# Issuing the tensor engine's full-width three-term products as two 256-column halves in the paired, plain and down-projection paths

A Trainium2 kernel in raw Bass, reviewed for correctness before it was run.

## The reference

~~~python
import math
import jax, jax.numpy as jnp
from jax import lax
import numpy as np
D_MODEL = 1024
BATCH = 1
SEQ = 512
DEPTH = 1
D_MIX = D_MODEL
D_POOL = D_MIX // 2
POOL_WINDOWS = (2, 4, 8, 16)
N_POOL_GROUPS = len(POOL_WINDOWS)
POOL_GROUP = D_POOL // N_POOL_GROUPS
D_GMLP = D_MIX - D_POOL
N_GMLP_HEADS = 8
GMLP_HEAD = D_GMLP // N_GMLP_HEADS
CHUNK = 128
D_FF = 2816
N_SUB = 3
N_MOD = 3
EPS = 1e-6
HALF_STEP = 0.5
kernel_name = "hybrid_pool_gmlp_macaron_adaln"
def rms_norm(x, g):
    xf = x.astype(jnp.float32)
    r = lax.rsqrt(jnp.mean(xf * xf, axis=-1, keepdims=True) + EPS)
    return (xf * r).astype(x.dtype) * g
def layer_norm(x, g, b):
    xf = x.astype(jnp.float32)
    mu = jnp.mean(xf, axis=-1, keepdims=True)
    var = jnp.mean(jnp.square(xf - mu), axis=-1, keepdims=True)
    return ((xf - mu) * lax.rsqrt(var + EPS)).astype(x.dtype) * g + b
def modulate(h, shift, scale):
    return h * (1.0 + scale[:, None, :]) + shift[:, None, :]
def swiglu(h, w_in, w_out):
    gu = h @ w_in
    g, u = jnp.split(gu, 2, axis=-1)
    return (jax.nn.silu(g) * u) @ w_out
def causal_multiscale_pool(xp, w_pool, pool_scale):
    B, S, _ = xp.shape
    xg = xp.reshape(B, S, N_POOL_GROUPS, POOL_GROUP)
    xf = xg.astype(jnp.float32)
    cs = jnp.cumsum(xf, axis=1)
    pos = jnp.arange(S, dtype=jnp.int32)
    outs = []
    for i, w in enumerate(POOL_WINDOWS):
        c_i = cs[:, :, i]
        c_prev = jnp.pad(c_i[:, :-w], ((0, 0), (w, 0), (0, 0)))
        cnt = jnp.minimum(pos + 1, w).astype(jnp.float32)[None, :, None]
        outs.append((c_i - c_prev) / cnt - xf[:, :, i])
    pooled = jnp.stack(outs, axis=2).astype(xp.dtype)
    mixed = jnp.einsum('bsgc,gcd->bsgd', pooled, w_pool)
    return mixed.reshape(B, S, D_POOL) * pool_scale
def chunked_spatial_gating(zb, ln_g, ln_b, w_spatial, b_spatial):
    B, S, _ = zb.shape
    z = jax.nn.gelu(zb)
    u, v = jnp.split(z, 2, axis=-1)
    v = layer_norm(v, ln_g, ln_b)
    vc = v.reshape(B, S // CHUNK, CHUNK, N_GMLP_HEADS, GMLP_HEAD)
    mask = jnp.tril(jnp.ones((CHUNK, CHUNK), dtype=bool))
    ws = jnp.where(mask[None], w_spatial, jnp.zeros((), w_spatial.dtype))
    sv = jnp.einsum('hts,bnshc->bnthc', ws, vc)
    sv = sv + jnp.transpose(b_spatial)[None, None, :, :, None]
    return u * sv.reshape(B, S, D_GMLP)
def setup_inputs(seed: int = 0) -> dict:
    key = jax.random.key(seed)
    ks = jax.random.split(key, 24)
    f32 = jnp.float32
    L, D = DEPTH, D_MODEL
    def nrm(k, shape, fan_in):
        return jax.random.normal(k, shape, f32) * (fan_in ** -0.5)
    def gain(k, shape):
        return 1.0 + 0.05 * jax.random.normal(k, shape, f32)
    return {
        "x": jax.random.normal(ks[0], (BATCH, SEQ, D), f32),
        "c": jax.random.normal(ks[1], (BATCH, D), f32),
        "w_ada": nrm(ks[2], (L, D, N_SUB * N_MOD * D), D),
        "b_ada": 0.02 * jax.random.normal(ks[3], (L, N_SUB * N_MOD * D), f32),
        "norm_ffn1_g": gain(ks[4], (L, D)),
        "ffn1_w_in": nrm(ks[5], (L, D, 2 * D_FF), D),
        "ffn1_w_out": nrm(ks[6], (L, D_FF, D), D_FF),
        "norm_mix_g": gain(ks[7], (L, D)),
        "w_mix_in": nrm(ks[8], (L, D, D_POOL + 2 * D_GMLP), D),
        "w_pool": nrm(ks[9], (L, N_POOL_GROUPS, POOL_GROUP, POOL_GROUP), POOL_GROUP),
        "pool_scale": gain(ks[10], (L, D_POOL)),
        "gmlp_ln_g": gain(ks[11], (L, D_GMLP)),
        "gmlp_ln_b": 0.02 * jax.random.normal(ks[12], (L, D_GMLP), f32),
        "w_spatial": nrm(ks[13], (L, N_GMLP_HEADS, CHUNK, CHUNK), CHUNK),
        "b_spatial": gain(ks[14], (L, N_GMLP_HEADS, CHUNK)),
        "w_mix_out": nrm(ks[15], (L, D_MIX, D), D_MIX),
        "norm_ffn2_g": gain(ks[16], (L, D)),
        "ffn2_w_in": nrm(ks[17], (L, D, 2 * D_FF), D),
        "ffn2_w_out": nrm(ks[18], (L, D_FF, D), D_FF),
        "norm_final_g": gain(ks[19], (D,)),
    }
def reference(x, c, w_ada, b_ada, norm_ffn1_g, ffn1_w_in, ffn1_w_out,
              norm_mix_g, w_mix_in, w_pool, pool_scale, gmlp_ln_g, gmlp_ln_b,
              w_spatial, b_spatial, w_mix_out, norm_ffn2_g, ffn2_w_in, ffn2_w_out,
              norm_final_g):
    B = x.shape[0]
    c_act = jax.nn.silu(c)
    for l in range(DEPTH):
        mod = (c_act @ w_ada[l] + b_ada[l]).reshape(B, N_SUB, N_MOD, D_MODEL)
        h = modulate(rms_norm(x, norm_ffn1_g[l]), mod[:, 0, 0], mod[:, 0, 1])
        x = x + HALF_STEP * mod[:, 0, 2][:, None, :] * swiglu(h, ffn1_w_in[l], ffn1_w_out[l])
        h = modulate(rms_norm(x, norm_mix_g[l]), mod[:, 1, 0], mod[:, 1, 1])
        proj = h @ w_mix_in[l]
        xa = proj[..., :D_POOL]
        zb = proj[..., D_POOL:]
        ya = causal_multiscale_pool(xa, w_pool[l], pool_scale[l])
        yb = chunked_spatial_gating(zb, gmlp_ln_g[l], gmlp_ln_b[l], w_spatial[l], b_spatial[l])
        mix = jnp.concatenate([ya, yb], axis=-1) @ w_mix_out[l]
        x = x + mod[:, 1, 2][:, None, :] * mix
        h = modulate(rms_norm(x, norm_ffn2_g[l]), mod[:, 2, 0], mod[:, 2, 1])
        x = x + HALF_STEP * mod[:, 2, 2][:, None, :] * swiglu(h, ffn2_w_in[l], ffn2_w_out[l])
    return rms_norm(x, norm_final_g)
_drawn_inputs = setup_inputs
def setup_inputs(seed=0):
    import zlib
    import numpy as np
    out = dict(_drawn_inputs(seed))
    spreads = {}
    factors = {'norm_ffn1_g': 2.728,
     'pool_scale': 2.871,
     'gmlp_ln_g': 4.97,
     'gmlp_ln_b': 27.477,
     'b_spatial': 3.495,
     'norm_ffn2_g': 3.579}
    for name, (base, spread) in spreads.items():
        noise = np.random.default_rng([zlib.crc32(name.encode()), seed]).standard_normal(out[name].shape)
        drawn = base * np.exp(spread * noise) if base else spread * noise
        out[name] = __import__('jax').numpy.asarray(drawn.astype(out[name].dtype))
    for name, factor in factors.items():
        out[name] = (out[name] * factor).astype(out[name].dtype)
    return out
~~~

## The kernel before

This version passed the check below.

Parts that the change does not touch are left out, as marked.

~~~python
from contextlib import ExitStack
import concourse.bass as bass
from concourse import mybir
P = 128
F32 = mybir.dt.float32
F32R = mybir.dt.float32r
ALU = mybir.AluOpType
ACT = mybir.ActivationFunctionType
EPS = 1e-6
HALF_STEP = 0.5
POOL_WINDOWS = (2, 4, 8, 16)
PAD = max(POOL_WINDOWS)
def build_program(nc, x, c, w_ada, b_ada, norm_ffn1_g, ffn1_w_in, ffn1_w_out, norm_mix_g, w_mix_in,
                  w_pool, pool_scale, gmlp_ln_g, gmlp_ln_b, w_spatial, b_spatial, w_mix_out,
                  norm_ffn2_g, ffn2_w_in, ffn2_w_out, norm_final_g, out):
    T, D = x.shape[1], x.shape[2]
    F = ffn1_w_out.shape[1]
    HEADS = w_spatial.shape[1]
    HC = D // 2 // HEADS
    KD, KF, KH = D // P, F // P, D // 2 // P
    NT = T // P
    NMOD = w_ada.shape[2] // P
    TILES = 2 * KD
    FULL = TILES * P
    PLAIN = (8, 2)
    UP1 = 0
    MIXIN = UP1 + PLAIN[0]
    MIXOUT = MIXIN + 2 + KD // 2
    UP2 = MIXOUT + KD // 2
    UP_AT, P_AT = (UP1, UP2), (0, PLAIN[0])
    NORM_OF = (0, 2)
    assert T == 512 and KF % 2 == 0 and D == 1024 and HEADS * HC == D // 2 and HC == 64
    FIRST = 2 * KD
    X_EVEN, X_ODD = (6, 0, 2, 4), (7, 5, 1, 3)
    FIRST_BANK = (7, 5)
    UNIT = 4 * P
    UNITS = (NMOD - FIRST) // 4
    Q = 32
    LINKS = KD + 2
    KA = KD // 2
    NQ = P // Q
    TH = T // 2
    HALVES = (slice(0, TH), slice(TH, T))
    LAST_BANK = (5, 3)
    MIX_LAST = ((2, 3), (5, 6))
    SPREAD = {1: (4, 6), 2: (4, 2)}
    def steps_of(ks, half):
        return [(k, slice(0, T) if half is None else HALVES[half], half) for k in ks]
    STEPS = {0: steps_of(range(KD), None),
             1: steps_of(range(KD // 2), 0) + steps_of(range(KD // 2), 1) + steps_of(range(KD // 2, KD), None),
             2: steps_of(range(KD), 0) + steps_of(range(KD), 1)}
    SCALED = (0, 1, 3, 4)
    HSUM_AT = ((0, HALVES[0]), (0, HALVES[1]), (KD // 2, HALVES[1]), (KD // 2, HALVES[0]))
    HSUMS = (1, 1 + KD // 2, 1 + KD, 1 + KD + KD // 2)
    HALVED = (0, 1, 2, MIXIN + 1, UP2 + 1)
    GF = KF // 2
    BL = KD // 2 * P
    SW = 7 * BL
    DN = GF * P
    D1_AT = SW - DN
    NS = tuple(KF - p for p in PLAIN)
    N0 = tuple(GF - p for p in PLAIN)
    PIECES = ((0, 2), (2, 5), (5, 7))
    EARLY, EARLY_K = (2, 4), 2 * BL // P
# ... lines 65 to 68 left out
    UP_ITEMS = tuple({up_item(f, n) for n in range(NS[f])} for f in range(2))
# ... lines 70 to 75 left out
    ADA_PLAIN = {0: (0,), 1: (1, 2), 2: (3,), 3: (4,), 4: (5, 6), 5: (7,)}
    ADA_IN = ((0, 2, 4, 6, 20, 21, 22, 23), (1, 3, 5, 7))
    HOSTED = ({down_item(0, g, m): 8 + 7 * g + m for g in range(2) for m in range(7 - 2 * g)},
              {down_item(1, 0, m): 24 + m for m in range(4)})
    TAKES = ((0, 2), (2, 8), (8, 12), (12, 13), (13, 14))
# ... lines 81 to 85 left out
    LONG_LAG = {1: KD * KD, 2: KD + 2}
    H_AT = {0: 0, 1: KD, 2: KD + len(STEPS[1])}
    X_AT = {0: 0, 1: KD - 1, 2: 2 * KD - 3}
    SQ_AT = {0: 0, 1: KD, 2: 2 * KD - 1}
    LAST_AT = {0: 0, 1: 2, 2: 6}
    DONE_AT = {1: 0, 2: 2, 3: 5}
    LAST_SQ = {1: (1, 2), 2: (4, 6), 3: (7, 8)}
# ... lines 93 to 97 left out
    NV = at
    ctx = ExitStack()
    with ctx:
        def sb(name, shape, dt=F32, scope=ctx):
            return scope.enter_context(nc.sbuf_tensor(name, shape, dt))
        def sem(name):
            return ctx.enter_context(nc.semaphore(name))
# ... lines 105 to 170 left out
        ps = ctx.enter_context(nc.psum_tensor("ps", [P, 8, T], F32))
        SUM, MOD = 6, 7
        MOD_ODD = 5
# ... lines 174 to 326 left out
        def _(sp):
# ... lines 328 to 389 left out
            def host_free(f, i):
                if i - 2 in HOSTED[f]:
                    sp.wait_ge(ada_link, used(HOSTED[f][i - 2]))
            def sw_free(f, i, whole=True):
                if i < 2:
                    sp.wait_ge(lo_ready, UP_AT[f] + PLAIN[f] - 1 + i)
# ... lines 396 to 401 left out
            def load_up(f, n):
# ... lines 403 to 407 left out
                for j, h, side in ((4, 0, 1), (0, 0, 0), (1, 0, 1), (6, 1, 1), (3, 1, 0)):
                    sp.dma_start(to[:, j], w_two[f][:, h, :, side, cols]).then_inc(sw_full[f][s], 16)
            def load_down2(f, g, m):
                i = down_item(f, g, m)
# ... lines 412 to 476 left out
        def _(pool):
# ... lines 478 to 502 left out
            for g, w in enumerate(POOL_WINDOWS):
# ... lines 504 to 507 left out
                while d < w:
                    if g and n == 0:
                        pool.wait_ge(pooled_ready, g)
                    dst = window[:, n % 2]
                    ins = nc.gpsimd.tensor_tensor(dst[:, PAD:PAD + T], src[:, PAD:PAD + T],
                                                  src[:, PAD - d:PAD - d + T], ALU.add)
                    d *= 2
                    n += 1
                    src = dst
                    if d < w:
                        ins.then_inc(win_link, 1)
# ... lines 519 to 524 left out
        def _(act):
            def split_hi(number):
                raw, hi, lo = ring(number)
                act.wait_ge(raw_full[number % 2], number // 2 * 32 + 32)
                if number >= 2:
                    act.wait_ge(chunk_done, number - 1)
                nc.scalar.copy(hi, raw).then_inc(hi_ready, 1)
            def h_his(n, i0, i1):
                for i in range(i0, i1):
                    k, cols, half = STEPS[n][i]
                    act.wait_ge(scaled, H_AT[n] + i + 1)
                    src = xs[:, k, cols] if n != 1 else work[:, SCALED[i % 4], cols]
                    nc.scalar.activation(h_hi[:, k, cols], src, ACT.Identity,
                                         bias=mod_col(3 * n, k)).then_inc(h_hi_ready, 1)
            def root(n, half):
# ... lines 540 to 543 left out
            def split_hi_part(number, part):
                raw, hi, lo = ring(number)
                if number == 0:
                    act.wait_ge(raw_full[0] if part else lead_full, 32 if part else 16)
# ... lines 548 to 551 left out
                c = slice(part * FULL // 2, (part + 1) * FULL // 2)
                ins = nc.scalar.copy(hi[:, c], raw[:, c])
                ins.then_inc(hi_half if part == 0 else hi_ready, 1)
            def load_vec(name, v):
# ... lines 556 to 588 left out
            def square(m, n):
                act.wait_ge(x_new, X_AT[n] + m + 1)
                act.wait_ge(sq_added, SQ_AT[n] + m + 1)
                nc.scalar.activation(work[:, 0, :], xT[:, m, :], ACT.Square).then_inc(sq_ready, 1)
            def square_half(m, half, n, dst):
                cols = HALVES[half]
                act.wait_ge(last_new, n)
                nc.scalar.activation(work[:, dst, cols], xT[:, m, cols], ACT.Square).then_inc(last_sq, 1)
            def copy_out_half(half):
                act.wait_ge(out_T, KD + half)
# ... lines 599 to 616 left out
            def plain_hi(f, j):
                act.wait_ge(prod_ready, P_AT[f] + j + 1)
                nc.scalar.copy(b_hi[:, j, :], work[:, 1, :]).then_inc(a_hi_ready, 1)
            def hsum_split(f, r):
                act.wait_ge(hsum_ready[f], HSUMS[r])
                k0, cols = HSUM_AT[r]
                nc.scalar.activation(sums_hi[:, r], xs[:, k0:k0 + KA, cols], ACT.Copy,
                                     scale=-1.0 if r == 2 else 1.0).then_inc(hsum_hi[f], 1)
            def cast_up(f, n, c):
# ... lines 626 to 676 left out
            def product_hi(f, n):
                act.wait_ge(b_prod[f], 2 * n + 2)
                nc.scalar.copy(b_hi[:, (PLAIN[f] + n) % GF, :], work[:, 1, :]).then_inc(b_hi_ready[f], 1)
            def up_slot(f, n):
                chained = up_item(f, n) and up_item(f, n) - 1 in UP_ITEMS[f]
# ... lines 682 to 834 left out
        def _(dve):
            def split_lo(number):
                raw, hi, lo = ring(number)
                dve.wait_ge(hi_ready, number + 1)
                nc.vector.tensor_tensor(lo, raw, hi.bitcast(F32), ALU.subtract).then_inc(lo_ready, 1)
            def split_lo_part(number, part):
                raw, hi, lo = ring(number)
                if part:
                    dve.wait_ge(hi_ready, number + 1)
                else:
                    dve.wait_ge(hi_half, HALVED.index(number) + 1)
                c = slice(part * FULL // 2, (part + 1) * FULL // 2)
                ins = nc.vector.tensor_tensor(lo[:, c], raw[:, c], hi[:, c].bitcast(F32), ALU.subtract)
                ins.then_inc(lo_ready if part else lo_half, 1)
            def invert(n, r):
# ... lines 850 to 859 left out
            def scale_step(n, i):
                k, cols, half = STEPS[n][i]
                if i >= 4 and n == 1:
                    dve.wait_ge(h_ready, H_AT[n] + i - 3)
                dst, src = xs[:, k, cols] if n != 1 else work[:, SCALED[i % 4], cols], xT[:, k, cols]
                if n == 0:
                    r = ps[:, SUM, :]
                elif half is not None:
                    r = ps[:, SPREAD[n][half], 0:TH]
                else:
                    b0, b1 = SPREAD[n]
                    r = ps[:, b0:b1 + 1:b1 - b0, 0:TH]
                    dst, src = (v.rearrange("p (a t) -> p a t", a=2) for v in (dst, src))
                nc.vector.scalar_tensor_tensor(dst, src, gs[:, n, k:k + 1], r, ALU.mult, ALU.mult)\
                    .then_inc(scaled, 1)
            def lo_step(n, i):
                k, cols, half = STEPS[n][i]
                dve.wait_ge(h_hi_ready, H_AT[n] + i + 1)
                nc.vector.scalar_tensor_tensor(
                    h_lo[:, k, cols], xs[:, k, cols] if n != 1 else work[:, SCALED[i % 4], cols],
                    mod_col(3 * n, k),
                    h_hi[:, k, cols].bitcast(F32), ALU.add, ALU.subtract).then_inc(h_ready, 1)
            def norm(n, i0, i1):
                def last_lo(i):
# ... lines 884 to 933 left out
            def ada_hosted(f, i):
                full, count = host_full[f][i % 2], 16 * hosted_before(f, i)
                ada_steps(HOSTED[f][i], lambda q: host_view(i % 2)[:, q, :], lambda q: (full, count))
            def update(m, n_mm, bank, gate):
                dve.wait_ge(chunk_done, n_mm)
                nc.vector.scalar_tensor_tensor(xT[:, m, :], ps[:, bank, :], gate, xT[:, m, :],
                                               ALU.mult, ALU.add).then_inc(x_new, 1)
            def update_half(m, half, bank, gate):
                cols = HALVES[half]
                nc.vector.scalar_tensor_tensor(xT[:, m, cols], ps[:, bank, cols], gate, xT[:, m, cols],
                                               ALU.mult, ALU.add).then_inc(last_new, 1)
            def add_squares(sq_n):
# ... lines 946 to 954 left out
            def finish(half):
                cols, n = HALVES[half], LAST_AT[2] + half + 1
                dve.wait_ge(last_done, DONE_AT[3] + half + 1)
                update_half(KD - 1, half, LAST_BANK[half], half_gate[:, 1, KD - 1:KD])
                dve.wait_ge(last_new, n)
                dve.wait_ge(out_T, KD - 1)
                nc.vector.tensor_scalar(work[:, 2, cols], xT[:, KD - 1, cols], vec("gfin", KD - 1), None,
                                        ALU.mult).then_inc(yg_scaled, 1)
                t = half * NT // 2
                invert(6 + half, r_tok[:, t:t + NT // 2])
                dve.wait_ge(out_copied, KD + half)
                nc.vector.tensor_scalar(out_tok[:, t, :], out_tok[:, t, :], r_tok[:, t:t + 1], None, ALU.mult)\
                    .then_inc(y_out_dve, 1)
            lo_half_cols, hi_half_cols = HALVES
            def hsum_1(f):
                nc.vector.tensor_tensor(xs[:, 0:KA, lo_half_cols], xs[:, 0:KA, lo_half_cols],
# ... lines 971 to 989 left out
            def hsum_rest(f, r):
                dve.wait_ge(hsum_hi[f], r + 1)
                k0, cols = HSUM_AT[r]
                if r == 2:
                    nc.vector.scalar_tensor_tensor(sums_lo[:, r], xs[:, k0:k0 + KA, cols], -1.0,
                                                   sums_hi[:, r].bitcast(F32), ALU.mult, ALU.subtract)\
                        .then_inc(hsum_lo[f], 1)
                else:
                    nc.vector.tensor_tensor(sums_lo[:, r], xs[:, k0:k0 + KA, cols], sums_hi[:, r].bitcast(F32),
                                            ALU.subtract).then_inc(hsum_lo[f], 1)
            def plain_product(f, j):
# ... lines 1001 to 1005 left out
            def plain_lo(f, j):
                dve.wait_ge(a_hi_ready, P_AT[f] + j + 1)
                nc.vector.tensor_tensor(b_lo[:, j, :], work[:, 1, :], b_hi[:, j, :].bitcast(F32), ALU.subtract)\
                    .then_inc(a_ready, 1)
            def add_blocks(f, n):
# ... lines 1011 to 1069 left out
            def product_rest(f, n):
                k = (PLAIN[f] + n) % GF
                dve.wait_ge(b_hi_ready[f], n + 1)
                nc.vector.tensor_tensor(b_lo[:, k, :], work[:, 1, :], b_hi[:, k, :].bitcast(F32), ALU.subtract)\
                    .then_inc(b_ready[f], 1)
            def update_part(f, m):
# ... lines 1076 to 1349 left out
            plain_product(1, 1)
            up_group(1, 0)
            for m in range(KD):
                if m == 0:
                    product_of(1, N0[1] - 1)
                    product_rest(1, N0[1] - 1)
                if m < KD - 1:
                    rest_down(1, 0, m + 1)
                else:
                    add_blocks(1, N0[1])
                    rest_up(1, N0[1], 0)
                    rest_up_early(1)
                if m == 0:
                    ada_hosted(1, down_item(1, 0, 0))
                    ada_hosted(1, down_item(1, 0, 1))
                else:
                    if m == 1:
                        take_mod(3)
                        half_gates(1, 0, KA, 4)
                        update_part(1, 0)
                    if m == 3:
                        take_mod(4)
                        half_gates(1, KA, KD, 5)
                    if m in (1, 2):
                        ada_hosted(1, down_item(1, 0, m + 1))
                    update_part(1, m)
            up_group(1, 1)
            for m in range(KD - 1):
                if m == 0:
                    product_of(1, NS[1] - 1)
                    product_rest(1, NS[1] - 1)
                    dve.wait_ge(b_ready[1], NS[1])
                    nc.vector.memset(work[:, 1, :], 0.0).then_inc(sq_added, 1)
                rest_down(1, 1, m + 1)
                update_last(1, m)
                final_gain(m)
                add_squares(X_AT[2] + m + 1)
            for half in range(2):
                finish(half)
        @block.tensor
        def _(pe):
            def product(dst, w_h, w_l, a_h, a_l, start, stop):
                nc.tensor.matmul(dst, w_h, a_h, start=start, stop=False)
                nc.tensor.matmul(dst, w_h, a_l, start=False, stop=False)
                return nc.tensor.matmul(dst, w_l, a_h, start=False, stop=stop)
            def pair(s, number, banks, src_hi, src_lo, wait_k=None):
                pe.wait_ge(lo_ready, number + 1)
                hi, lo = pair_view(w_hi, s), pair_view(w_lo, s)
                for k in range(KD):
                    if wait_k:
                        wait_k(k)
                    for g in range(2):
                        ins = product(ps[:, banks[g], :], hi[:, g, k, :], lo[:, g, k, :],
                                      src_hi[:, k, :], src_lo[:, k, :], k == 0, k == KD - 1)
                ins.then_inc(chunk_done, 1)
            def sum_units(n):
                u0, u1 = TAKES[n]
                pe.wait_ge(ada_link, u1 * LINKS)
                pe.wait_ge(dve_const, 2 + PAD + P // Q)
                if n:
                    pe.wait_ge(mod_link, n * (P // Q))
                nc.tensor.matmul(ps[:, MOD, 0:(u1 - u0) * UNIT // Q], fold[:],
                                 ada_part[:, u0:u1, :].rearrange("p u b -> p (u b)"), start=True, stop=True)\
                    .then_inc(ada_summed, 1)
            def transpose_out(m):
                pe.wait_ge(yg_scaled, m + 1)
                if m:
                    pe.wait_ge(out_copied, m)
                for t in range(NT):
                    ins = nc.tensor.transpose(ps[:, SUM, t * P:(t + 1) * P], work[:, 2, t * P:(t + 1) * P],
                                              ident[:])
                ins.then_inc(out_T, 1)
            def transpose_half(half):
                pe.wait_ge(yg_scaled, KD + half)
                pe.wait_ge(out_copied, KD - 1)
                for t in range(NT // 2):
                    c = half * TH + t * P
                    ins = nc.tensor.transpose(ps[:, (SUM, 4)[half], t * P:(t + 1) * P], work[:, 2, c:c + P],
                                              ident[:])
                ins.then_inc(out_T, 1)
            def sum_columns(src, t0, t1, start, stop):
                for t in range(t0, t1):
                    ins = nc.tensor.matmul(ps[:, MOD, t:t + 1], work[:, src, t * P:(t + 1) * P],
                                           ones[:, 0:1], start=start and t == t0, stop=stop and t == t1 - 1,
                                           skip_group_check=True)
                return ins
            def sum_blocks(added):
                pe.wait_ge(sq_added, added)
                sum_columns(1, 0, NT, True, False)
            def sum_last(n, half, srcs):
                pe.wait_ge(last_sq, LAST_SQ[n][half])
                if half:
                    pe.wait_ge(root_ready, 2 * n)
                for src in srcs:
                    ins = sum_columns(src, half * NT // 2, (half + 1) * NT // 2, False, src == srcs[-1])
                ins.then_inc(sum_done, 1)
            def spread(n, bank, cols):
                pe.wait_ge(diag_ready, n)
                nc.tensor.matmul(ps[:, bank, 0:cols.stop - cols.start], ones[:], work[:, 2, cols],
                                 start=True, stop=True).then_inc(r_spread, 1)
            def pair_half(s, number, k, g, bank, half, src_hi, src_lo):
                cols = HALVES[half]
                hi, lo = pair_view(w_hi, s), pair_view(w_lo, s)
                return product(ps[:, bank, cols], hi[:, g, k, :], lo[:, g, k, :], src_hi[:, k, cols],
                               src_lo[:, k, cols], k == 0, k == KD - 1)
            pe.wait_ge(consts, 2)
            pe.wait_ge(vec_full, 16 * len(rows))
            nc.tensor.transpose(ps[:, SUM, 0:NV], vrow[0:NV, :], ident[0:NV, 0:NV]).then_inc(vec_T, 1)
            for t in range(NT):
                pe.wait_ge(x_full[t], 16)
                for k in range(KD):
                    if t == 0 and k == SUM:
                        pe.wait_ge(vcol_ready, 1)
                    ins = nc.tensor.transpose(ps[:, k, t * P:(t + 1) * P], x_tok[:, t, k * P:(k + 1) * P], ident[:])
                    if t == NT - 1:
                        ins.then_inc(x_T, 1)
            def first_rows_of(k):
                bank = FIRST_BANK[k % 2]
                pe.wait_ge(first_full[k], 32)
                if k < 2:
# ... lines 1470 to 1472 left out
                for q in range(KD):
                    for b in range(NQ):
                        ins = nc.tensor.matmul(ps[b * Q:(b + 1) * Q, bank, 0:2 * Q], c_wide[:, q, :],
                                               first_w(k)[:, :, q, b * Q:(b + 1) * Q],
                                               start=q == 0, stop=q == KD - 1)
                ins.then_inc(first_rows, 1)
            def first_products(j, s):
                pe.wait_ge(h_ready, j + 1)
                hi, lo = pair_view(w_hi, s), pair_view(w_lo, s)
                for g in range(2):
                    if j == 0 and g == 0:
                        pe.wait_ge(lo_half, s + 1)
                    elif j == 0:
                        pe.wait_ge(lo_ready, s + 1)
                    ins = product(ps[:, 2 * s + g, :], hi[:, g, j, :], lo[:, g, j, :],
                                  h_hi[:, j, :], h_lo[:, j, :], j == 0, j == KD - 1)
                    if j == 0 and s == 0 and g == 0:
                        first_rows_of(1)
                if j == KD - 1:
                    ins.then_inc(chunk_done, 1)
            pe.wait_ge(cact_ready, 1)
            first_rows_of(0)
            pe.wait_ge(x_even, 1)
            spread(1, SUM, slice(0, T))
            pe.wait_ge(x_even, KD // 2)
            pe.wait_ge(x_odd, KD // 2)
            first_products(0, 0)
            first_products(1, 0)
            first_rows_of(2)
            for j in range(2):
                first_products(j, 1)
            for k in range(3, KD - 1):
                first_rows_of(k)
                first_products(k - 1, 0)
                if k == KD - 2:
                    first_rows_of(KD - 1)
                first_products(k - 1, 1)
            for s in range(2):
                for j in range(KD - 2, KD):
                    first_products(j, s)
            pe.wait_ge(first_turned, KD)
            def plain(f, j):
                number = UP_AT[f] + j
                hi, lo = pair_view(w_hi, number % 2), pair_view(w_lo, number % 2)
                for g in range(2):
                    if g == 0:
                        pe.wait_ge(lo_half, HALVED.index(number) + 1)
                    else:
                        pe.wait_ge(lo_ready, number + 1)
                    for k in range(KD):
                        ins = product(ps[:, 2 * (j % 2) + g, :], hi[:, g, k, :], lo[:, g, k, :], h_hi[:, k, :],
                                      h_lo[:, k, :], k == 0, k == KD - 1)
                ins.then_inc(chunk_done, 1)
            def half_product(j, dst, src_hi, src_lo, start, stop):
                w_h, w_l = sw_block(sw_hi, j), lo_block(j)
                for k in range(KA):
                    nc.tensor.matmul(dst, w_h[:, k, :], src_hi[:, k, :], start=start and k == 0, stop=False,
                                     skip_group_check=True)
                    nc.tensor.matmul(dst, w_h[:, k, :], src_lo[:, k, :], start=False, stop=False,
                                     skip_group_check=True)
                    ins = nc.tensor.matmul(dst, w_l[:, k, :], src_hi[:, k, :], start=False,
                                           stop=stop and k == KA - 1, skip_group_check=True)
                return ins
            def strassen(f, n):
                i = up_item(f, n)
                a, b = n % 2 * 2, n % 2 * 2 + 1
                t0, t1 = HALVES
                if n < 2:
                    pe.wait_ge(prod_ready, P_AT[f] + PLAIN[f] - 1 + n)
                else:
                    pe.wait_ge(b_prod[f], 2 * n - 2)
                if f == 0 and n == 0:
                    pe.wait_ge(hsum_lo[f], 4)
                pe.wait_ge(sw_lo_ready[f], pieces(f, i) + 1)
                half_product(0, ps[:, a, t0], h_hi[:, 0:KA, t0], h_lo[:, 0:KA, t0], True, False)\
                    .then_inc(q_done[f], 1)
                if f and n == 0:
                    pe.wait_ge(hsum_lo[f], 1)
                half_product(1, ps[:, b, t1], sums_hi[:, 0], sums_lo[:, 0], True, False).then_inc(sw_used[f], 1)
                if n == N0[f]:
                    pe.wait_ge(early_lo[f], 2)
                else:
                    pe.wait_ge(sw_lo_ready[f], pieces(f, i) + 2)
                pe.wait_ge(q_kept[f], 4 * n + 1)
                if f and n == 0:
                    pe.wait_ge(hsum_lo[f], 2)
                half_product(2, ps[:, a, t0], sums_hi[:, 2], sums_lo[:, 2], False, False).then_inc(q_done[f], 1)
                pe.wait_ge(q_kept[f], 4 * n + 2)
                half_product(3, ps[:, b, t0], h_hi[:, KA:KD, t0], h_lo[:, KA:KD, t0], False, True)
                if n == N0[f]:
                    pe.wait_ge(sw_lo_ready[f], pieces(f, i) + 2)
                pe.wait_ge(q_kept[f], 4 * n + 3)
                if f and n == 0:
                    pe.wait_ge(hsum_lo[f], 3)
                half_product(4, ps[:, a, t0], sums_hi[:, 1], sums_lo[:, 1], False, False).then_inc(sw_used[f], 1)
                pe.wait_ge(sw_lo_ready[f], pieces(f, i) + 3)
                half_product(5, ps[:, b, t1], h_hi[:, KA:KD, t1], h_lo[:, KA:KD, t1], False, True)\
                    .then_inc(q_done[f], 1)
                pe.wait_ge(q_kept[f], 4 * n + 4)
                if f and n == 0:
                    pe.wait_ge(hsum_lo[f], 4)
                half_product(6, ps[:, a, t0], sums_hi[:, 3], sums_lo[:, 3], False, True).then_inc(sw_used[f], 1)
            def b_tile(f, g, k):
                if g == 0 and k < PLAIN[f]:
                    pe.wait_ge(a_ready, P_AT[f] + k + 1)
                else:
                    pe.wait_ge(b_ready[f], g * GF + k - PLAIN[f] + 1)
            def down2(f, g, m, between=None):
                if m:
                    pe.wait_ge(sw_lo_ready[f], pieces(f, down_item(f, g, m)) + 1)
                else:
                    pe.wait_ge(early_lo[f], 3 if g else 1)
                if g == 0 and m >= 2:
                    pe.wait_ge(x_part[f], m - 1)
                elif m < 2 and g == 1:
                    pe.wait_ge(x_part[f], KD)
                elif m >= 2:
                    pe.wait_ge(x_new, X_AT[NORM_OF[f]] + m - 1)
                hi, lo = (v.rearrange("p (k n) -> p k n", n=P) for v in (down_hi(m), down_lo(m)))
                for k in range(GF):
                    if m == 0:
                        b_tile(f, g, k)
                        if k == EARLY_K:
                            pe.wait_ge(sw_lo_ready[f], pieces(f, down_item(f, g, 0)) + 1)
                    if between:
                        between(k)
                    ins = product(ps[:, 4 + m % 2, :], hi[:, k, :], lo[:, k, :], b_hi[:, k, :], b_lo[:, k, :],
                                  k == 0, k == GF - 1)
                ins.then_inc(sw_used[f], 1)
            def down2_half(m, half, between=None):
                cols = HALVES[half]
                hi, lo = (v.rearrange("p (k n) -> p k n", n=P) for v in (down_hi(m), down_lo(m)))
                for k in range(GF):
                    if between:
                        between(k)
                    ins = product(ps[:, LAST_BANK[half], cols], hi[:, k, :], lo[:, k, :], b_hi[:, k, cols],
                                  b_lo[:, k, cols], k == 0, k == GF - 1)
                ins.then_inc(last_done, 1)
            pe.wait_ge(prod_ready, 1)
            plain(0, 2)
            for j in range(3, PLAIN[0]):
                pe.wait_ge(prod_ready, j - 1)
                pair(j % 2, UP1 + j, (2 * (j % 2), 2 * (j % 2) + 1), h_hi, h_lo)
            for n in range(N0[0]):
                strassen(0, n)
            sum_units(0)
            for m in range(KD):
                down2(0, 0, m)
            for n in range(N0[0], NS[0]):
                strassen(0, n)
            for m in range(KD - 1):
                if m == KD - 2:
                    sum_units(1)
                down2(0, 1, m)
            def beside(k):
                if k == 4:
                    sum_last(1, 0, (0,))
                if k == 8:
                    spread(2, SPREAD[1][0], HALVES[0])
            pe.wait_ge(x_new, KD - 2)
            pe.wait_ge(sw_lo_ready[0], pieces(0, down_item(0, 1, KD - 1)) + 1)
            down2_half(KD - 1, 0)
            pe.wait_ge(mod_link, 2 * (P // Q))
            sum_blocks(KD)
            down2_half(KD - 1, 1, beside)
            def v_tiles(s, k, t0, t1):
                hi, lo = (v_view(w) for w in ring(MIXIN + s)[1:])
                ks = 4 * s + k
                for t in range(t0, t1):
                    ts = slice(t * P, (t + 1) * P)
                    first, final = ks == 0, ks == KD - 1
                    nc.tensor.matmul(ps[:, t, :], h_hi[:, ks, ts], hi[:, k, :], start=first, stop=False)
                    nc.tensor.matmul(ps[:, t, :], h_hi[:, ks, ts], lo[:, k, :], start=False, stop=False)
                    ins = nc.tensor.matmul(ps[:, t, :], h_lo[:, ks, ts], hi[:, k, :], start=False, stop=final)
                return ins
            pe.wait_ge(lo_ready, MIXIN + 1)
            for half in range(2):
                for k in range(KD // 2):
# ... lines 1651 to 1654 left out
                    if half == 0 and k == 1:
                        spread(3, SPREAD[1][1], HALVES[1])
            ins.then_inc(chunk_done, 1)
            pe.wait_ge(lo_half, HALVED.index(MIXIN + 1) + 1)
# ... lines 1659 to 1665 left out
            for q in range(2):
                for h in range(4):
                    ins = nc.tensor.transpose(ps[:, 6 + q, h * P:(h + 1) * P], ws_raw[:, 4 * q + h, :],
                                              ident[:])
                ins.then_inc(ws_T, 1)
            pair(0, MIXIN + 2, (4, 5), h_hi, h_lo)
            pe.wait_ge(v_gelu, NT)
            pair(1, MIXIN + 3, (0, 1), h_hi, h_lo)
            pair(0, MIXIN + 4, (2, 3), h_hi, h_lo)
            pe.wait_ge(xa_ready, KH)
            pair(1, MIXIN + 5, (4, 5), h_hi, h_lo)
            pe.wait_ge(mix_full, 16 * (3 + HEADS))
            pe.wait_ge(ws_ready, 2)
            for g in range(KH):
                pe.wait_ge(pooled_ready, g + 1)
                nc.tensor.matmul(ps[:, (6, 7, 0, 1)[g], :], wp[:, g, :], pooled[:, g, :], start=True,
                                 stop=True).then_inc(mixed, 1)
            pe.wait_ge(vn_ready, NT)
            for g in range(KH):
                pe.wait_ge(u_ready if g < 2 else y_ready, 2)
                for n in range(NT):
                    for i in range(2):
                        h = 2 * g + i
                        ins = nc.tensor.matmul(
                            ps[i * HC:(i + 1) * HC, (2, 3, 6, 7)[g], n * P:(n + 1) * P],
                            v_tok[:, n, h * HC:(h + 1) * HC], wsT[:, h, :], start=True, stop=True)
                ins.then_inc(spatial, 1)
            def y_block(k):
# ... lines 1694 to 1709 left out
            for half in range(2):
                for g in range(2):
                    for k in range(KD):
# ... lines 1713 to 1716 left out
                        if half == 1 and g == 1 and k == 0:
                            spread(4, SPREAD[2][0], HALVES[0])
                        ins = pair_half(1, UP2 - 1, k, g, MIX_LAST[half][g], half, y_hi, y_lo)
                    if not (half and g):
# ... lines 1721 to 1724 left out
            for half in range(2):
                for k in range(KD):
                    pe.wait_ge(h_ready, H_AT[2] + half * KD + k + 1)
                    for g in range(2):
                        ins = pair_half(0, UP2, k, g, g, half, h_hi, h_lo)
                    if half == 0 and k == 1:
                        sum_last(2, 1, (2, 0))
                    if half == 0 and k == 4:
                        spread(5, SPREAD[2][1], HALVES[1])
            ins.then_inc(chunk_done, 1)
            pe.wait_ge(prod_ready, P_AT[1])
            plain(1, 1)
            def units_beside(k, n):
                if k == GF // 2 + 1:
                    pe.wait_ge(root_ready, 5)
                    sum_units(n)
# ... lines 1741 to 1750 left out
            for m in range(KD - 1):
                down2(1, 1, m, lambda k, m=m: transpose_out(m - 1) if m and k == GF // 2 else None)
            pe.wait_ge(x_new, X_AT[2] + KD - 2)
            pe.wait_ge(sw_lo_ready[1], pieces(1, down_item(1, 1, KD - 1)) + 1)
# ... lines 1755 to 1760 left out
_INS = ["x", "c", "w_ada", "b_ada", "norm_ffn1_g", "ffn1_w_in", "ffn1_w_out", "norm_mix_g", "w_mix_in",
        "w_pool", "pool_scale", "gmlp_ln_g", "gmlp_ln_b", "w_spatial", "b_spatial", "w_mix_out",
        "norm_ffn2_g", "ffn2_w_in", "ffn2_w_out", "norm_final_g"]
def kernel(**inputs):
# ... lines 1765 to 1767 left out
    from concourse.bass_utils import run_bass_kernel_spmd as _run
    nc = _bacc.Bacc("TRN2", target_bir_lowering=False, num_devices=1)
    arrays, args = {}, []
    for name in _INS:
        a = _np.ascontiguousarray(inputs[name])
        arrays[f"in_{name}_dram"] = a
        args.append(nc.dram_tensor(f"in_{name}_dram", a.shape, _mybir.dt.from_np(a.dtype),
                                   kind="ExternalInput").ap())
    x = inputs["x"]
    args.append(nc.dram_tensor("out_dram", x.shape, _mybir.dt.from_np(_np.dtype(x.dtype)),
# ... lines 1778 to 1782 left out
~~~

## The change

In `pair`, `plain` and `down2` the helper `product` streams 512 token columns for each of the three split-precision terms. The new `product_halves` issues the same three terms for each 256-column half of the same PSUM bank, so `pair`, `plain` and `down2` run at the matmul width that the Strassen and half-width paths already use. Weights, operands, banks and semaphore increments stay as they were. The contraction loop still opens accumulation at its first step and closes it at its last.

~~~diff
--- before.py
+++ after.py
@@ -1391,17 +1391,24 @@
             def product(dst, w_h, w_l, a_h, a_l, start, stop):
                 nc.tensor.matmul(dst, w_h, a_h, start=start, stop=False)
                 nc.tensor.matmul(dst, w_h, a_l, start=False, stop=False)
                 return nc.tensor.matmul(dst, w_l, a_h, start=False, stop=stop)
+            def product_halves(bank, w_h, w_l, a_h, a_l, start, stop):
+                for cols in HALVES:
+                    dst = ps[:, bank, cols]
+                    nc.tensor.matmul(dst, w_h, a_h[:, cols], start=start, stop=False, skip_group_check=True)
+                    nc.tensor.matmul(dst, w_h, a_l[:, cols], start=False, stop=False, skip_group_check=True)
+                    ins = nc.tensor.matmul(dst, w_l, a_h[:, cols], start=False, stop=stop, skip_group_check=True)
+                return ins
             def pair(s, number, banks, src_hi, src_lo, wait_k=None):
                 pe.wait_ge(lo_ready, number + 1)
                 hi, lo = pair_view(w_hi, s), pair_view(w_lo, s)
                 for k in range(KD):
                     if wait_k:
                         wait_k(k)
                     for g in range(2):
-                        ins = product(ps[:, banks[g], :], hi[:, g, k, :], lo[:, g, k, :],
-                                      src_hi[:, k, :], src_lo[:, k, :], k == 0, k == KD - 1)
+                        ins = product_halves(banks[g], hi[:, g, k, :], lo[:, g, k, :],
+                                             src_hi[:, k, :], src_lo[:, k, :], k == 0, k == KD - 1)
                 ins.then_inc(chunk_done, 1)
             def sum_units(n):
                 u0, u1 = TAKES[n]
                 pe.wait_ge(ada_link, u1 * LINKS)
@@ -1519,10 +1526,10 @@
                         pe.wait_ge(lo_half, HALVED.index(number) + 1)
                     else:
                         pe.wait_ge(lo_ready, number + 1)
                     for k in range(KD):
-                        ins = product(ps[:, 2 * (j % 2) + g, :], hi[:, g, k, :], lo[:, g, k, :], h_hi[:, k, :],
-                                      h_lo[:, k, :], k == 0, k == KD - 1)
+                        ins = product_halves(2 * (j % 2) + g, hi[:, g, k, :], lo[:, g, k, :], h_hi[:, k, :],
+                                             h_lo[:, k, :], k == 0, k == KD - 1)
                 ins.then_inc(chunk_done, 1)
             def half_product(j, dst, src_hi, src_lo, start, stop):
                 w_h, w_l = sw_block(sw_hi, j), lo_block(j)
                 for k in range(KA):
@@ -1595,10 +1602,10 @@
                         if k == EARLY_K:
                             pe.wait_ge(sw_lo_ready[f], pieces(f, down_item(f, g, 0)) + 1)
                     if between:
                         between(k)
-                    ins = product(ps[:, 4 + m % 2, :], hi[:, k, :], lo[:, k, :], b_hi[:, k, :], b_lo[:, k, :],
-                                  k == 0, k == GF - 1)
+                    ins = product_halves(4 + m % 2, hi[:, k, :], lo[:, k, :], b_hi[:, k, :], b_lo[:, k, :],
+                                         k == 0, k == GF - 1)
                 ins.then_inc(sw_used[f], 1)
             def down2_half(m, half, between=None):
                 cols = HALVES[half]
                 hi, lo = (v.rearrange("p (k n) -> p k n", n=P) for v in (down_hi(m), down_lo(m)))
~~~

## The check

The check is the build for the chip, then a run in the instruction-level simulator with its race detector on. The run must end, and the outputs must be finite and agree with the reference within bounds. The ways it can end:

A. it passes
B. a data race: two accesses to the same memory (SBUF, PSUM or DRAM) that nothing orders, a PSUM bank conflict among them
C. a semaphore race: a wait that different increments can meet, or an increment or clear that is not ordered with a wait and can change what the wait sees
D. deadlock or hang: instructions wait on each other for ever, whether the build finds the cycle, the simulator stops, or the run times out
E. NaN or inf turns up in an output or on the way
F. wrong values: finite, but they differ from the reference by more than the check allows
G. a read of memory that was never written or still holds another tile's data, or an access out of bounds
H. the build refuses the kernel: no space, an operand or instruction that the hardware rules do not allow, or a check of the builder such as low-precision accumulation
I. the chip stops the program with an error

## The review, before the run

**Scope.** Only TensorE matmuls change: their issue order and column width, `skip_group_check=True`, and a `start` for each half. Each call still returns its last matmul, and the callers attach the same `then_inc(chunk_done, 1)` or `then_inc(sw_used[f], 1)` to it.

**Semaphores and hangs.** There is one increment per `pair`, `plain` or `down2` call, as before, and no wait was added or moved. Matmuls complete in program order, so the increment on the second half's last term also covers the first half. Safe.

**Races and bank conflicts.** The banks are unchanged: `banks[g]`, `2 * (j % 2) + g` and `4 + m % 2`. The readers wait on the same counts, and all new writes come from one engine. Operand waits (`lo_half`, `lo_ready`, `b_tile`, `early_lo`) still precede both halves. Safe.

**Shapes and build.** `a_h[:, cols]` slices a `[128, 512]` view into 256 columns, and `dst` is `[128, 256]` inside one bank. `half_product` already uses this width and `skip_group_check=True`. The accumulation-group check is therefore off for the new matmuls and will not object.

**Uninitialised reads.** Both halves get a `start=True` write at k = 0, so every column holds finite data before it is read. No NaN source appears.

**Accumulation state (least trust).** `product_halves` passes `start` to both halves, and its callers pass `k == 0`. The two halves share one 2 KiB bank: `ps` is `[P, 8, T]` in F32 with T = 512. The Trainium skill's page "PSUM — Partial Sum Buffer" says a start matmul clears the written-bits of the whole bank over the quadrants it writes, not just its own columns. The data stays, but the next non-start matmul overwrites wherever the bit is clear.

Trace of one bank in `pair`:
- k = 0, columns 0:256: start writes and sets the bits, and two more terms accumulate. The data holds the k = 0 sum.
- k = 0, columns 256:512: the first term has `start=True` and clears the bits of all 512 columns. It sets only 256:512 again, and two terms accumulate there.
- k = 1, columns 0:256: the `w_h, a_h` term has `start=False` but the bits are clear, so it overwrites. The k = 0 sum is lost. The bits are now set, so later terms add.
- k = 1, columns 256:512: the bits are set and it adds correctly.

Tokens 0–255 therefore lose the k = 0 block of every affected contraction. That is 1 of KD = 8 blocks in `plain` and `pair`, and 1 of GF = 11 in each `down2` pass (F = 2816, KF = 22). With random weights this is roughly 35 % and 30 % rms error in those products. It enters both FFNs and part of the mix input and the mix output, far beyond rounding.

The old code relies on the same bank-wide clear. `sum_columns` sets `start=start and t == t0`, one start for four columns of bank `MOD`, so columns 1–3 overwrite stale contents only because column 0's start cleared them. The kernel passed that way, which is consistent with this rule.

Other half-width code avoids the problem. `pair_half` at `UP2` finishes all k of half 0 before half 1 starts. `down2_half` puts its halves in different banks through `LAST_BANK`. The new helper interleaves the two halves inside the k loop, which neither of those does. A start on the first half's first term only would have been right, since the second half would then find clear bits and overwrite.

**Numerics otherwise.** The three-term order per element is unchanged. The wrong sums stay finite, and the norms after them do not produce inf.

Chances: A 3 %, B 1 %, C 0 %, D 0 %, E 1 %, F 93 %, G 1 %, H 1 %, I 0 %.

Forecast: F

## The result

The version gave wrong values.

~~~text
output 0 (1, 512, 1024): relative error 4.306e-01 (under 2e-2 is asked for); farthest at (0, 42, 156): 5.200105667114258 for -0.2865801155567169
~~~

## Why

**The fault.** `product_halves` runs `for cols in HALVES:` inside the callers' k loop and passes the same `start` to the first term of both halves. All three callers give `k == 0`, so two start matmuls go to one PSUM bank at k = 0, one for columns 0:256 and one for 256:512. `ps` is declared `[P, 8, T]` in F32 with T = 512, so both halves lie in the same 2 KiB bank.

The Trainium skill's PSUM page states that a start matmul clears the written-bits of the whole bank on the quadrants it writes. The data stays. A later matmul without start adds where the bit is set and overwrites where it is clear.

**Order of events in one bank**
1. k = 0, columns 0:256: the start overwrites, the bits are set, and two more terms add.
2. k = 0, columns 256:512: the start clears all 512 bits and then sets only 256:512.
3. k = 1, columns 0:256: the first term has `start=False` but finds clear bits. It overwrites, and the whole k = 0 block is lost.
4. Every later step adds normally. Columns 256:512 are complete.

Columns are tokens here, so tokens 0–255 lose one k block in each affected contraction. That is 1 of 8 blocks in `pair` and `plain`, and 1 of 11 in each `down2` pass. For blocks of similar size the rms loss is about sqrt(1/8) = 35 % and sqrt(1/11) = 30 %.

These products feed both FFNs, the mix input and the mix output. The sums stay finite, so the tool reports a relative error of 4.306e-01 rather than NaN. The farthest element, token 42, lies in the damaged half.

**Why nothing else objected.** All the new writes come from one engine in order, the readers wait on the same counts as before, and every address is written before it is read. The new matmuls carry `skip_group_check=True`, and the run went through to the value comparison.

**Evidence in the code that passed.** `strassen` opens bank `b` with `half_product(1, ps[:, b, t1], ..., True, False)` and then writes `half_product(3, ps[:, b, t0], ..., False, True)`. Inside `strassen` the t0 columns of bank `b` receive no start. In `strassen(0, 0)` they come out right only because the t1 start cleared their bits, which earlier full-width products in that bank had set. `sum_columns` relies on the same thing.

**Smallest repair (not run).** No repair is shown. Within `product_halves`, give the first term `start=start and cols.start == 0`. The first half's start then clears the bank. The second half's first term finds clear bits and overwrites, and both halves add from k = 1 on. Nothing else writes the bank between the two halves, because `down2` calls `between(k)` before the product. This would remove the cause rather than hide it.

Two other repairs fit the evidence. One, also not run, is to finish all k of one half before starting the other, as the `UP2` loop does with `pair_half`. The other is to go back to `product`, which is the version that passed.

Dropping `skip_group_check=True` would not restore the lost sums. The unchanged semaphore increments have no part in the fault, and the column slices address the right data.

**Not settled.** No run separates the three call sites or splits the 0.43 among them. Only one wrong element is printed, so the damage pattern over tokens is derived from the code. Whether the accumulation-group check would have refused the kernel without `skip_group_check=True` is not shown.

## On a chip

The chip would lose the same partial sums and raise no error, so the output would be silently wrong. This rests on the skill's PSUM page, which reports measurements on trn2 that a second start in the same bank and quadrants clears the first group's bits and makes its next matmul overwrite; this kernel was not run on a chip.

## The review in hindsight

The review was right. The deciding step was to trace one bank through k = 0 and k = 1 with both halves' starts, ending at "the `w_h, a_h` term has `start=False` but the bits are clear, so it overwrites".

It then checked that the simulator follows the bank-wide clear by pointing at `sum_columns`, which gives one start for four columns and had passed. It also contrasted the safe half-width code, `pair_half` and `down2_half`.

It cited `half_product` only as a precedent for the width and for `skip_group_check=True`. The pair of calls for bank `b` in `strassen` was a closer witness: one start on t1, then t0 without a start. That pair is also the pattern the helper needed. The omission did not affect the forecast.

## What to carry to other kernels

When a matmul is split by columns within one PSUM bank, count the start flags per bank and quadrant, not per output slice. With `skip_group_check=True`, a second start before the first slice has finished accumulating discards that slice's partial sum without an error. Check which arrangement the code follows: one start, on the first matmul issued in the bank; one slice's whole contraction finished before the next slice starts; or separate banks. For the first, check also that this start writes every quadrant the later slices write, that the slices use disjoint columns, and that no other start reaches the bank before all of them are done. Where `skip_group_check=True` is set, trace the written-bits by hand through the first two contraction steps.
